# A change to a kernel

A Trainium2 kernel in raw Bass. Each change is traced through the code before it is run; then its result is given, and at the end why.

## The inputs

From the reference program:

~~~python
D_MODEL = 1024
BATCH = 1
SEQ = 256
DEPTH = 2
N_MEM = 256
N_EVEN = (DEPTH + 1) // 2
N_ODD = DEPTH // 2
EPS = 1e-6
ROPE_THETA = 10000.0
GLA_HEADS = 4
GLA_DK = D_MODEL // 16
GLA_DV = D_MODEL // 8
GLA_GATE_RANK = 16
GLA_TAU = 16.0
GLA_CHUNK = 64
SB_HEADS = 8
SB_DH = D_MODEL // 16
SB_Q_BLOCK = 128
MOBA_HEADS = 8
MOBA_DH = D_MODEL // 16
MOBA_BLOCK = 256
MOBA_TOPK = 3
MOBA_Q_BLOCK = 64
RG_WIDTH = D_MODEL // 2
RG_BLOCKS = 8
RG_BDIM = RG_WIDTH // RG_BLOCKS
RG_CONV = 4
RG_C = 8.0
XA_HEADS = 4
XA_DH = D_MODEL // 8
PEER_HEADS = 8
PEER_NKEYS = 128
PEER_N = PEER_NKEYS * PEER_NKEYS
PEER_DQ = D_MODEL // 4
PEER_TOPK = 16
PEER_T_BLOCK = 128
EVEN_WIDTHS = (GLA_HEADS * GLA_DK, GLA_HEADS * GLA_DK, GLA_HEADS * GLA_DV, GLA_HEADS * GLA_DV,
               GLA_GATE_RANK, SB_HEADS * SB_DH, SB_HEADS * SB_DH, SB_HEADS * SB_DH)
EVEN_IN = sum(EVEN_WIDTHS)
EVEN_OUT = GLA_HEADS * GLA_DV + SB_HEADS * SB_DH
ODD_IN = sum(ODD_WIDTHS)
~~~

The reference program's inputs, by name, type and shape:

~~~text
x: float32 [1, 256, 1024]
mem: float32 [1, 256, 1024]
positions: int32 [1, 256]
ev_norm: float32 [1, 1024]
ev_w_in: float32 [1, 1024, 3088]
ev_gla_gate_up: float32 [1, 16, 256]
ev_gla_gate_b: float32 [1, 256]
ev_gla_out_norm: float32 [1, 128]
ev_w_out: float32 [1, 1024, 1024]
od_norm: float32 [1, 1024]
od_w_in: float32 [1, 1024, 2560]
od_q_norm: float32 [1, 64]
od_k_norm: float32 [1, 64]
od_conv_w: float32 [1, 4, 512]
od_conv_b: float32 [1, 512]
od_gate_a_w: float32 [1, 8, 64, 64]
od_gate_a_b: float32 [1, 512]
od_gate_x_w: float32 [1, 8, 64, 64]
od_gate_x_b: float32 [1, 512]
od_lambda: float32 [1, 512]
od_w_out: float32 [1, 1024, 1024]
xa_norm: float32 [2, 1024]
xa_mem_norm: float32 [2, 1024]
xa_wq: float32 [2, 1024, 512]
xa_wkv: float32 [2, 1024, 1024]
xa_q_norm: float32 [2, 128]
xa_k_norm: float32 [2, 128]
xa_wo: float32 [2, 512, 1024]
ffn_norm: float32 [2, 1024]
peer_wq: float32 [2, 1024, 2048]
peer_subkeys: float32 [2, 8, 2, 128, 128]
peer_u: float32 [2, 16384, 1024]
peer_v: float32 [2, 16384, 1024]
~~~

## The kernel

This version passes the check below. Parts that the changes do not touch are left out, as marked.

~~~python
import math
from contextlib import ExitStack
import concourse.bass as bass
import numpy as np
from concourse import mybir
D = 1024
T = 256
M = 256
P = 128
KC = D // P
TT = T // P
LAYERS = 2
# ... lines 13 to 25 left out
EV = dict(gq=0, gk=256, gv=512, gr=1024, gg=1536, sq=1552, sk=2064, sv=2576)
OD = dict(mq=0, mk=512, mv=1024, rx=1536, rg=2048)
RING = 4
BLOCK = 4096
AHEAD_PLACES = dict(pq001=2, pq002=4, pq003=1)
HELD = dict(od_mk=2)
VECS = {}
# ... lines 33 to 41 left out
CONSTS = {}
# ... lines 43 to 47 left out
SLOTS = 8
UNITS = PAIRS * TT
DIAGS = 4
# ... lines 51 to 68 stand in the diff
MO_ORDER = (0, 2, 1, 3, 4, 6, 5, 7)
EARLY_HEADS = ((0, 1), (1, 1), (2, 2), (4, 2), (6, 2))
def tail_from(l, t):
    return LATER_FROM[t] if l else FIRST_FROM[t] + TAIL_LAG[t]
# ... lines 73 to 80 left out
def level_pairs(t):
    r = list(level_range(t))
    return [r[i:i + 2] for i in range(0, len(r), 2)]
# ... lines 84 to 89 left out
def constants():
    c = np.zeros((P, NCONST), np.float32)
    def put(name, a):
        at, n = CONSTS[name]
        c[:, at:at + n] = np.asarray(a, np.float32).reshape(P, n)
    p, f = np.arange(P)[:, None], np.arange(P)[None, :]
    put("ident", p == f)
    put("ones", np.ones((P, P)))
    put("head_ones", p // 64 == f // 64)
# ... lines 99 to 102 left out
    put("rot", rot)
    put("tri", p >= f)
    put("past", np.concatenate([p < f, np.ones((P, P)), p < f], 1))
    low = np.where(f <= p, 0.0, -1e30)
    put("causal", np.concatenate([low, np.zeros((P, P)), low], 1))
    lev = [(p // (2 * m) == f // (2 * m)) & (p % (2 * m) < m) & (f % (2 * m) >= m) for m in LEVELS[1:]]
    put("levels", np.concatenate(lev + [p == f], 1))
    put("swap", (p + 64) % P == f)
    put("iota", np.broadcast_to(np.arange(PE_K), (P, PE_K)))
    put("inv_freq", 10000.0 ** (-(np.arange(P) % 32).astype(np.float64) * 2 / MO_D))
    return c
def weight_blocks(d):
    out = []
    def rest(l, t):
        out.append((f"xq{l}{t}", d[f"xq{l}"], f"xq{l}{t}"))
        out.append((f"xo{l}{t}", d[f"xo{l}"], f"xo{l}{t}.1"))
        out.extend((f"pq{l}{t}{b}", d[f"pq{l}_{b}"], f"pq{l}{t}.{b if l or t or b else 'h'}") for b in range(4))
    for t in range(TT):
        for n in ("sq", "sk", "sv", "qk", "gv", "gr"):
            out.append((f"ev_{n}{t}", d[f"ev_{n}"], f"{n}.{t}"))
        if t == 0:
            out.append(("xv0", d["xv0"], "xv0.1"))
            out.append(("xk0", d["xk0"], "xk0.1"))
        out += [(f"out0{t}{b}", d[f"ev_out{b}"], f"out0{t}.{b}") for b in range(2)]
        rest(0, t)
    out.append(("xk1", d["xk1"], "xk1.1"))
    out.append(("xv1", d["xv1"], "xv1.1"))
    for t in range(TT):
        for n in ("rx", "mq", "mk", "mv", "rg"):
            if t == 0 or f"od_{n}" not in HELD:
                out.append((f"od_{n}{t}", d[f"od_{n}"], f"{n}.{1 if f'od_{n}' in HELD else t}"))
# ... lines 134 to 136 left out
def ring_places(blocks):
    last, uses, places = {}, {}, []
    names = [name for name, _, _ in blocks]
    early, late = names.index("xq00"), names.index("od_rx0")
    turn = 0
    for b, name in enumerate(names):
        turn = 0 if b in (early, late) else turn
# ... lines 144 to 148 left out
        places.append((s, uses.get(s, 0), last.get(s)))
        uses[s] = uses.get(s, 0) + 1
        last[s] = b
# ... lines 152 to 164 stand in the diff
        slots += [(FIRST_FROM[n] - NORM_AHEAD[n] + 1 - FIRST_FROM[0], 5 * n, f"mean_ev.{n}") for n in range(TT)]
    slots += [(s + TAIL_LAG[t], 4, n) for s, n in tail_jobs(0, t)]
    return [n for _, _, n in sorted(slots, key=lambda x: x[:2])]
def tail_jobs(l, t):
    e = f"{l}{t}"
    jobs = [(44, f"out{e}.0"), (48, f"out{e}.1"), (53, f"mean_xa{e}"), (56, f"xq{e}"), (61, f"xqn{e}"),
            (64, f"xs{e}.0"), (64, f"xs{e}.1"), (68, f"xt{e}.0"), (68, f"xt{e}.1"), (70, f"xm{e}"),
            (72, f"xo{e}.0"), (74, f"xo{e}.1"), (77, f"mean_ffn{e}"), (80, f"pq{e}.0")]
    if l == t == 0:
        jobs += [(81, f"xr{e}.0"), (81, f"xr{e}.1"), (81, f"ps{e}.0"), (82, f"pq{e}.h"), (84, f"pq{e}.1"), (85, f"ps{e}.h"),
# ... lines 175 to 181 stand in the diff
    def put(names, banks):
        for n, name in enumerate(names):
            bank[name] = banks[n % len(banks)]
            jobs.append(name)
    accumulators, front = [0, 1, 2, 3], [4, 5, 6, 7]
    for t in range(TT):
# ... lines 188 to 194 stand in the diff
                put([f"{kind}{l}.{t}.{b}" for b in range(2)], accumulators[2 * t:2 * t + 2])
    late = ["xk1.0", "xk1.1", "xkn1.0", "xkn1.1", "xv1.0", "xv1.1"]
    for t in range(TT):
        late += [f"mean_od.{t}", f"rx.{t}", f"mq.{t}", f"mk.{t}", f"ga.{t}", f"gx.{t}", f"mv.{t}", f"qn.{t}", f"kn.{t}",
                 f"rot{t}.0", f"rot{t}.1"] + [f"ms{t}.{j}" for j in range(4)] + [f"rg.{t}"]
        late += [f"mt{t}.{j}" for j in range(4)] + [f"mm.{t}"] + [n for _, n in tail_jobs(1, t)]
    put(late, front)
    uses, out = {}, {}
    for name in jobs:
# ... lines 204 to 207 left out
def trunk(nc, d, out_d):
# ... lines 209 to 215 left out
    with ExitStack() as ctx:
        def sb(name, shape, dt=F):
# ... lines 218 to 220 left out
        xT = sb("xT", [P, KC, T])
        hT = sb("hT", [P, KC, T])
        memT = sb("memT", [P, KC, M])
        mixT = sb("mixT", [P, KC, T])
        sqb = sb("sqb", [P, KC * T])
        ring = sb("ring", [P, RING, BLOCK])
        arena = sb("arena", [P, 16384])
        vecs = sb("vecs", [P, NVEC])
        cst = sb("cst", [P, NCONST])
        w_gg = sb("w_gg", [P, KC, GLA_RANK])
        gate_up = sb("gate_up", [GLA_RANK, 2 * P])
        w_rg = sb("w_rg", [P, 2, 4, P])
        cosT = sb("cosT", [P, T])
        sinT = sb("sinT", [P, T])
        kv = sb("kv", [P, 2048])
        knT = kv[:, 0:1024].rearrange("p (h m) -> p h m", m=M)
        vM = kv[:, 1024:2048].rearrange("p (m n) -> p m n", n=512)
        red = sb("red", [P, T])
        rstd = sb("rstd", [P, T])
        small = sb("small", [P, 256])
        idxT = sb("idxT", [P, T], U32)
        gateT = sb("gateT", [P, T])
        xrow = sb("xrow", [P, TT, D])
        gelus = sb("gelus", [P, SLOTS])
        gains = sb("gains", [P, SLOTS])
        iota = sb("iota_bf", [P, PE_K], BF)
        rstdh = sb("rstdh", [P, P])
        ones_row = cst[:, CONSTS["ones"][0]:CONSTS["ones"][0] + 1].to_broadcast([P, T])
        def const(name):
            at, n = CONSTS[name]
            return cst[:, at:at + n]
        def vec(name):
            at, n = VECS[name]
            return vecs[:, at:at + n]
        ident, ones, head_ones = const("ident"), const("ones"), const("head_ones")
        late = mixT[:].rearrange("p c t -> p (c t)")
# ... lines 257 to 267 left out
        slot = [arena[:, j * 2 * D:(j + 1) * 2 * D] for j in range(SLOTS)]
# ... lines 269 to 277 left out
        hh = heads_of(h_flat[:, 0:1024])
        mixh = heads_of(late[:, 0:1024])
        sqh, sqf = heads_of(sqb[:, 0:1024]), heads_of(h_flat[:, 1024:2048])
        FIRST = [(arena[:, 0:BLOCK], arena[:, BLOCK:2 * BLOCK]), (ring[:, 2, :], spare)]
        sqT = [heads_of(f[:, 1536:2048]) for f, _ in FIRST]
        skT = [heads_of(xrow[:, 1, 0:512]), heads_of(FIRST[1][0][:, 2048:2560])]
        sv = [xrow[:, 1, 512:1024], FIRST[1][0][:, 2560:3072]]
        gqk = [heads_of(f[:, 0:512]) for f, _ in FIRST]
        gv = [yrow[:, 0:512], FIRST[1][0][:, 512:1024]]
# ... lines 287 to 291 left out
        go, gsq, groot = [f[:, 2048:2560] for f, _ in FIRST], [f[:, 2560:3072] for f, _ in FIRST], [s[:, 0:512] for _, s in FIRST]
# ... lines 293 to 349 left out
        half_sq, half_root, half_ready = ([sem(f"half_{what}_{at}") for at in ("mix", "xa", "ffn")]
# ... lines 351 to 386 left out
        KIND = {"ev": 0, "od": 0, "xa": 1, "ffn": 2}
# ... lines 388 to 403 left out
        def _(sp):
            at, _ = CONSTS["levels"]
# ... lines 406 to 421 left out
            sp.dma_start(cst[:, 2 * P:at], d["consts"][:, 2 * P:at]).then_inc(in_rest, 16)
            load(2)
            load(3)
            sp.dma_start(cst[:, at:NCONST], d["consts"][:, at:NCONST]).then_inc(in_mem, 16)
# ... lines 426 to 429 left out
            for b in range(RING, len(BLOCKS)):
                load(b)
                if BLOCKS[b][0] == "out010":
                    full(sp, f"zr.1.{sb_rounds(1) - 1}")
                    sp.dma_start(masks[1], d["consts"][:, at:NCONST]).then_inc(masks_in, 16)
# ... lines 435 to 446 left out
        def _(pe):
            opened = [0] * BANKS
            clock = [FIRST_FROM[0]]
            def until(g):
                while clock[0] <= g:
                    yield
# ... lines 453 to 483 left out
            def experts(l, t, fronts, previous=None):
                acc = [job(f"acc{l}.{t}.{b}") for b in range(2)]
                if l:
                    residual_rows(t, acc)
                for k in range(PAIRS):
                    u = t * PAIRS + k
                    if u or l:
                        clock[0] = l * UNITS + u + 1
                        for f in fronts:
                            next(f, None)
                    pe.wait_ge(weighed, l * UNITS + u + 1)
                    v = slot[slot_of(u)][:, D:2 * D]
                    for b in range(2):
                        for r in range(2):
                            rows_in = slice(64 * r, 64 * r + 64)
                            col = 64 * (r ^ b)
                            last = mm(acc[b][0][col:col + 64], diag[rows_in, u % DIAGS, rows_in],
                                      v[rows_in, b * BANK:(b + 1) * BANK], l == k == 0, k == PAIRS - 1)
                            if b == 1:
                                last.then_inc(expert_mm[r], 1)
                    if previous and previous[0] == 0 and k == BACK_LAG + 1:
                        back(*previous)
                    if u == l == 0:
                        clock[0] = 1
                        for f in fronts:
                            next(f, None)
                for r in range(2):
                    pe.wait_ge(expert_mm[r], l * UNITS + (t + 1) * PAIRS)
                for o, done in acc:
                    pe.sem_inc(done, 1)
            def column_means(name, l, t):
                kind = KIND[name]
                o, done = job(f"mean_{name}{l}{t}" if kind else f"mean_{name}.{t}")
                for c in range(KC):
                    if c % 4 == 0:
                        pe.wait_ge(half_sq[kind], 2 * (2 * l + t) + c // 4 + 1)
                    last = mm(o[:, 0:P], ones, (sqf if name == "ev" else sqh)[:, c, :], c == 0, c == KC - 1)
                last.then_inc(done, 1)
            def features4(name, block_name, width, col, src, nk, beats, norm=None, between=None):
                for j in range(4):
                    yield from until(beats[j])
                    if j == 0:
                        o, done = job(name)
                        w = weights(block_name, width)
                    for k in range(nk):
                        if norm and j == 0:
                            pe.wait_ge(half_ready[norm[0]], KC * norm[1] + k + 1)
                        last = mm(o[:, j * P:(j + 1) * P], w[:, k, col + j * P:col + (j + 1) * P], src[:, k, :],
                                  k == 0, k == nk - 1)
                    if j == 3:
# ... lines 534 to 543 stand in the diff
                    last = mm(o, hh[:, k, :], w[:, k, :], k == 0, k == KC - 1)
# ... lines 545 to 569 stand in the diff
                def columns_of(i, kt):
                    c = (i * tiles + kt) * P
# ... lines 572 to 574 left out
                for p in range(sb_rounds(t) + 1):
                    mine = list(enumerate(sb_heads(t, p)))
                    if p < sb_rounds(t):
                        yield from until(g + every * p)
                        if p == 0:
                            copied(pe, f"sq.{t}", f"sk.{t}")
                        o, done = job(f"zs.{t}.{p}")
                        for i, h in mine:
# ... lines 583 to 589 stand in the diff
                        rem = soft[p % 2]
                        for i, h in mine:
                            q = sqT[t][rows_of(h), h // 2, :]
# ... lines 593 to 598 left out
                    if p:
                        pe.wait_ge(sb_wt, sb_count(t, p - 1))
                        if p == 1:
                            copied(pe, f"sv.{t}")
                        o, done = job(f"so.{t}.{p - 1}")
                        for i, h in enumerate(sb_heads(t, p - 1)):
                            for kt in range(tiles):
                                last = mm(o[rows_of(h), i * P:(i + 1) * P], sv[kt][:, h * 64:(h + 1) * 64],
                                          stick[:, columns_of(i, kt)], kt == 0, kt == t)
# ... lines 608 to 614 stand in the diff
                    last = mm(o[:, a * P:(a + 1) * P], gate_up[:, a * P:(a + 1) * P], ggT[t][0:GLA_RANK, :])
                last.then_inc(done, 1)
                def operands(i):
                    if i == len(LEVELS):
# ... lines 619 to 625 stand in the diff
                    for par in range(2):
                        r = slice(64 * par, 64 * par + 64)
                        o, done = job(f"lv.{t}.{j}.{par}")
                        for n, i in enumerate(levels):
                            q_, k_ = operands(i)
                            for a in range(2):
# ... lines 632 to 638 stand in the diff
                for h in range(4):
                    a, par = h // 2, h % 2
                    c = slice(h * P, (h + 1) * P)
                    last = mm(o[:, c], gv[t][:, c], attn[t][:, par, a, :], True, t == 0)
# ... lines 643 to 649 stand in the diff
            def memory0():
                g = FIRST_FROM[0]
                yield from until(g + 24)
# ... lines 653 to 671 left out
                for i, slots in ((0, (42, 43, 45, 47)), (1, (57, 57, 66, 70))):
                    for k in range(KC):
                        yield from until(g + slots[k // 2])
# ... lines 675 to 679 left out
            def memory1():
                at = MEMORY_FROM
                for i in range(2):
                    for j in range(2):
                        for k in range(KC):
                            if k % 4 == 0:
                                yield from until(at + 4 * i + 2 * j + k // 4)
# ... lines 687 to 694 left out
                yield from until(at + 9)
# ... lines 696 to 699 left out
                for i in range(2):
                    for k in range(KC):
                        yield from until(at + 10 + 8 * i + k)
# ... lines 703 to 708 left out
            def later(t):
                g = LATER_FROM[t]
                def beats(first):
                    return [g + first + j for j in range(4)]
                yield from until(g + 9)
                column_means("od", 1, t)
                yield from features4(f"rx.{t}", f"od_rx{t}", 512, 0, hh, KC, beats(11), (KIND["od"], 2 + t))
# ... lines 716 to 783 left out
            def tail(l, t):
                g, q = tail_from(l, t), 2 * l + t
                e = f"{l}{t}"
                def beats(first, step=1):
                    return [g + first + j // (2 if step == 0 else 1) for j in range(4)]
# ... lines 789 to 833 left out
                for b in range(2):
                    yield from features4(f"xo{e}.{b}", f"xo{e}", 1024, 512 * b, oh, XA_H, beats(72 + 2 * b, 0))
                yield from until(g + 77)
                column_means("ffn", l, t)
                def flip_rows(n):
                    o, done = job(f"xr{e}.{n}")
                    for c in range(4):
                        last = nc.tensor.transpose(o[:, c * P:(c + 1) * P], hh[:, 4 * n + c, :], ident)
                    last.then_inc(done, 1)
                def key_scores(n, part="", of=range(4)):
                    copied(pe, f"pq{e}.{part or n}")
                    if n == 0:
                        pe.wait_ge(sub_loaded, 32 * (q + 1))
                    o, done = job(f"ps{e}.{part or n}")
# ... lines 848 to 851 left out
                def first_heads():
                    w = weights(f"pq{e}0")
                    for i, part in enumerate(("0", "h")):
                        o, done = job(f"pq{e}.{part}")
                        for j in range(2):
                            for k in range(KC):
                                if i == j == 0:
                                    pe.wait_ge(half_ready[KIND["ffn"]], KC * q + k + 1)
                                c = (2 * i + j) * P
                                last = mm(o[:, c:c + P], w[:, k, c:c + P], hh[:, k, :], k == 0, k == KC - 1)
# ... lines 862 to 875 left out
                    yield
                yield from until(g + 80)
# ... lines 878 to 887 stand in the diff
                    yield from later(t)
            first = [mixer(0), breaking(0), gla(0), memory0(), tail(0, 0)]
            ahead = [mixer(1), breaking(1), gla(1), tail(0, 1), memory1(), laters()]
            for c in range(FIRST_FROM[0], 0):
                clock[0] = c + 1
                for f in first + ahead:
                    next(f, None)
# ... lines 895 to 901 stand in the diff
        def _(act):
            count = [0]
            clock = [FIRST_FROM[0]]
            def until(g):
                while clock[0] <= g:
                    yield
# ... lines 908 to 925 left out
            def squares(name, l, t, i):
                dst = (sqf if name == "ev" else sqh)[:, 4 * i:4 * i + 4, :]
                fn(dst, half(xT, t)[:, 4 * i:4 * i + 4, :], ACT.Square).then_inc(half_sq[KIND[name]], 1)
            def root(name, job_name):
# ... lines 930 to 932 left out
                fn(rstdh[:], rstdh[:], ACT.Exp, scale=-0.5).then_inc(half_root[KIND[name]], 1)
# ... lines 934 to 957 left out
            def experts(l, t, fronts, closed):
                for k in range(PAIRS):
                    u = t * PAIRS + k
                    r = u % SLOTS
                    if l == t == 0 and k in GATES_AT:
                        exponentials(*EARLY_HEADS[GATES_AT[k]], GATES_AT[k])
                    act.wait_ge(dotted, l * UNITS + u + 1)
                    fn(gelus[:, r:r + 1], dots[:, k:k + 1], ACT.Gelu).then_inc(gelu_done, 1)
                    act.wait_ge(gelu_done, l * UNITS + u + 1)
                    gates_ready(l, u)
                    fn(gains[:, r:r + 1], gelus[:, r:r + 1], ACT.Copy, scale=gateT[:, u:u + 1]).then_inc(gain_done, 1)
                    act.wait_ge(gain_done, l * UNITS + u + 1)
                    if l or u >= DIAGS:
                        taken(act, l, u - DIAGS)
                    fn(diag[:, u % DIAGS, :], ident, ACT.Copy, scale=gains[:, r:r + 1]).then_inc(weighed, 1)
                    if closed and k == BACK_LAG:
                        rows_out(*closed[-1], closed[-2] if len(closed) > 1 else None)
                    clock[0] = l * UNITS + u + 1
                    for f in fronts:
                        next(f, None)
            def mixer(t):
                g, plan = FIRST_FROM[t], PLAN[t]
                yield from until(g - NORM_AHEAD[t])
                if t == 0:
                    load_table(EXP_LN_SET)
                    act.wait_ge(in_x, 16)
                squares("ev", 0, t, 0)
# ... lines 985 to 1001 stand in the diff
                yield from until(g + plan["gr_out"])
                copy_out(f"gr.{t}", grT[t])
            def breaking(t):
                g = FIRST_FROM[t] + PLAN[t]["sb"]
                width = SB_H // sb_rounds(t) * (t + 1) * P
                def weigh(p):
                    o = full(act, f"zr.{t}.{p}")
                    if p:
                        full(act, f"so.{t}.{p - 1}")
                    fn(stick[:, 0:width], o[:, 0:width], ACT.Exp).then_inc(bank_free(f"zr.{t}.{p}"), 1)
                def soften(p):
                    o = full(act, f"zs.{t}.{p}")
                    a = soft[p % 2][:, 0:width]
                    if p >= 2:
                        full(act, f"zr.{t}.{p - 2}")
# ... lines 1017 to 1019 left out
                def mixed(p):
                    h = sb_heads(t, p)
                    r, n = slice(64 * (h[0] % 2), 64 * (h[0] % 2) + 64), len(h)
                    o = full(act, f"so.{t}.{p}")
                    fn(mixh[r, 4 + h[0] // 2:4 + h[0] // 2 + n, :], heads_of(o[r, 0:n * P]), ACT.Copy)\
                        .then_inc(bank_free(f"so.{t}.{p}"), 1)
                for p in range(sb_rounds(t) + 1):
                    yield from until(g + 2 + PLAN[t]["sb_step"] * p)
                    if t:
                        load_table(EXP_LN_SET)
                    if p:
                        weigh(p - 1)
# ... lines 1032 to 1038 stand in the diff
                yield from until(g + 26)
                copied(act, f"gate.{t}")
                link(fn(gl[t], gy[t], ACT.Abs))
# ... lines 1042 to 1044 left out
                for i, m in enumerate(LEVELS):
# ... lines 1046 to 1051 left out
                    if i == 0:
                        fn(e, e, ACT.Exp, scale=-1.0 / GLA_TAU).then_inc(decay_ready, 1)
                        continue
# ... lines 1055 to 1068 stand in the diff
                fn(groot[t], o, ACT.Ln, scale=1.0 / GLA_DV, bias=EPS).then_inc(bank_free(f"gn.{t}"), 1)
                copied(act, f"gn.{t}")
                fn(groot[t], groot[t], ACT.Exp, scale=-0.5).then_inc(gla_root, 1)
            def memory0():
                g = FIRST_FROM[0]
# ... lines 1074 to 1103 left out
            def memory1():
                at = MEMORY_FROM
                for i in range(2):
                    yield from until(at + 4 * i + 4)
                    copy_out(f"xk1.{i}", knT[:, 2 * i:2 * i + 2, :])
                    key_squares(1, i)
                yield from until(at + 10)
                load_table(EXP_LN_SET)
                key_roots(1)
                for i in range(2):
                    yield from until(at + 18 + 8 * i)
                    copy_out(f"xv1.{i}", vM[:, i, :])
            def later(t):
# ... lines 1117 to 1127 left out
                for i, name in enumerate(("mq", "mk")):
                    yield from until(g + 19 + 4 * i)
                    if i == 1:
                        act.wait_ge(lam_b, 1)
                        for j, gate in enumerate(("ga", "gx")):
                            o = full(act, f"{gate}.{t}")
# ... lines 1134 to 1136 left out
                            ins.then_inc(bank_free(f"{gate}.{t}"), 1)
# ... lines 1138 to 1180 left out
            def tail(l, t):
# ... lines 1182 to 1218 left out
                    copied(act, f"xo{e}.{i}")
                    squares("ffn", l, t, i)
                yield from until(g + 79)
# ... lines 1222 to 1228 stand in the diff
                        for i, part in enumerate(("0", "h")):
                            o = full(act, f"pq{e}.{part}")
                            fn(qph[:, 0, 2 * i:2 * i + 2, :], heads_of(o[:, 2 * i * P:2 * (i + 1) * P]), ACT.Copy)\
# ... lines 1232 to 1238 stand in the diff
                    if q and n in (1, 2):
                        copy_out(f"xr{e}.{n - 1}", xrow[:, t, (n - 1) * BANK:n * BANK])
                    if q or n:
                        copy_out(f"ps{e}.{n}", lateh[:, n * BANK:(n + 1) * BANK])
# ... lines 1243 to 1250 left out
            first = [mixer(0), breaking(0), gla(0), memory0(), tail(0, 0)]
            ahead = [mixer(1), breaking(1), gla(1), tail(0, 1), memory1(), laters()]
            for c in range(FIRST_FROM[0], 0):
                clock[0] = c + 1
                for f in first + ahead:
                    next(f, None)
# ... lines 1257 to 1263 stand in the diff
        def _(dve):
            V = nc.vector
            count = [0]
            clock = [FIRST_FROM[0]]
            def until(g):
                while clock[0] <= g:
                    yield
# ... lines 1271 to 1278 left out
            def normed(name, l, t):
                dve.wait_ge(half_root[KIND[name]], 2 * l + t + 1)
                gain = vec(f"{name}_norm" if KIND[name] == 0 else f"{name}_norm{l}")
                for c in range(KC):
                    V.scalar_tensor_tensor(hh[:, c, :], half(xT, t)[:, c, :], gain[:, c:c + 1], rstdh[:], ALU.mult, ALU.mult)\
                        .then_inc(half_ready[KIND[name]], 1)
# ... lines 1285 to 1295 left out
            def best_keys(l, t, first, n):
                in_psum = l == t == 0 and first < 4
                name = f"ps{l}{t}.{'h' if in_psum and first else first // 4}"
# ... lines 1299 to 1324 left out
            def candidates(l, first, n):
# ... lines 1326 to 1328 left out
                for a0, na, nb, at in RECTS:
# ... lines 1330 to 1413 left out
            def unit(l, u):
                landed(dve, l, u)
                ut = slot[slot_of(u)][:, 0:D]
# ... lines 1417 to 1435 left out
            def experts(l, t, fronts, closed):
                for k in range(PAIRS):
                    unit(l, t * PAIRS + k)
                    if l == t == 0 and k - GATES_LAG in GATES_AT:
                        of = GATES_AT[k - GATES_LAG]
                        softmax(0, *EARLY_HEADS[of], of)
                    if l == t == 0 and k in ROUTE_AT:
                        route_early(ROUTE_AT[k][0], 2, ROUTE_AT[k][1])
                    if closed and closed[-1][0] == 0 and k == BACK_LAG + 4:
                        add_back(*closed[-1])
                    clock[0] = l * UNITS + t * PAIRS + k + 1
                    for f in fronts:
# ... lines 1448 to 1454 stand in the diff
                else:
                    full(dve, "pq00.3")
                normed("ev", 0, t)
            def breaking(t):
                g = FIRST_FROM[t] + PLAN[t]["sb"]
# ... lines 1460 to 1465 left out
                def remain(p):
                    o = full(dve, f"zs.{t}.{p}")
                    dve.wait_ge(sb_soft, sb_count(t, p))
                    a = by_head(soft[p % 2])
                    V.scalar_tensor_tensor(a, by_head(o), 0.0, a, ALU.max, ALU.add).then_inc(bank_free(f"zs.{t}.{p}"), 1)
                    copied(dve, f"zs.{t}.{p}")
                    V.scalar_tensor_tensor(a, a, -1.0, past, ALU.mult, ALU.mult).then_inc(sb_rem, 1)
                def mask(p):
                    copied(dve, f"zr.{t}.{p}")
                    w = by_head(stick)
                    V.scalar_tensor_tensor(w, w, 1.0, past, ALU.min, ALU.mult).then_inc(sb_wt, 1)
                for p in range(sb_rounds(t) + 1):
                    yield from until(g + 3 + PLAN[t]["sb_step"] * p)
# ... lines 1479 to 1484 left out
            def gla(t):
                g = FIRST_FROM[t] + PLAN[t]["gla"]
                def operands(i):
                    m = LEVELS[i]
                    dve.wait_ge(decay_ready, decay_count(t, i))
                    if i == 0:
                        copied(dve, f"qk.{t}")
# ... lines 1492 to 1503 left out
                def scores(j, levels):
                    for par in range(2):
                        name = f"lv.{t}.{j}.{par}"
                        o = full(dve, name)
                        for n, i in enumerate(levels):
                            s = heads_of(o[:, 2 * n * P:2 * (n + 1) * P])
                            if i == 0:
                                ins = V.tensor_copy(far[t][:, par], s)
                            else:
                                mask = masks[t][:, (i - 1) * P:i * P].bitcast(I32).rearrange("p (o q) -> p o q", o=1)\
                                    .to_broadcast([P, 2, P])
                                ins = V.copy_predicated(attn[t][:, par], mask, s)
                            if i != levels[-1]:
# ... lines 1517 to 1523 stand in the diff
                    .then_inc(bank_free(f"gate.{t}"), 1)
                yield from until(g + 27)
# ... lines 1526 to 1550 left out
                todo = level_pairs(t)
                for j in range(len(todo) + 2):
                    if j < len(todo):
                        for n, i in enumerate(todo[j]):
                            yield from until(g + 31 + PLAN[t]["lv_step"] * j + n)
                            if n == 0 and j:
                                full(dve, f"lv.{t}.{j - 1}.0")
                                full(dve, f"lv.{t}.{j - 1}.1")
# ... lines 1559 to 1563 left out
                    if j >= 1 and j - 1 < len(todo):
                        yield from until(g + 33 + PLAN[t]["lv_step"] * j)
                        scores(j - 1, todo[j - 1])
                    if j == (4 if t else 2):
# ... lines 1568 to 1574 stand in the diff
            def rotary_angles():
                ang, kk, tmp = cosT[:], FIRST[0][1][:, 512:512 + T], FIRST[0][1][:, 768:768 + T]
                link(V.tensor_copy(ang, sinT[:].bitcast(I32)))
# ... lines 1578 to 1590 left out
            def memory0():
                g = FIRST_FROM[0]
# ... lines 1593 to 1597 left out
                sq = [sqb[:, c * T:(c + 1) * T] for c in range(KC)]
                link(V.tensor_tensor(red[:], sq[0], sq[1], ALU.add))
                for c in range(2, KC - 1):
                    link(V.tensor_tensor(red[:], red[:], sq[c], ALU.add))
                V.tensor_tensor(red[:], red[:], sq[KC - 1], ALU.add).then_inc(summed, 1)
# ... lines 1603 to 1624 left out
            def memory1():
                at = MEMORY_FROM
                yield from until(at + 12)
# ... lines 1628 to 1734 left out
            def tail(l, t):
# ... lines 1736 to 1741 left out
                normed("xa", l, t)
# ... lines 1743 to 1761 left out
                normed("ffn", l, t)
# ... lines 1763 to 1778 left out
            first = [mixer(0), breaking(0), gla(0), memory0(), tail(0, 0)]
            ahead = [mixer(1), breaking(1), gla(1), tail(0, 1), memory1(), laters()]
            for c in range(FIRST_FROM[0], 0):
                clock[0] = c + 1
                for f in first + ahead:
                    next(f, None)
# ... lines 1785 to 1791 stand in the diff
            V.tensor_copy(yrow[:, 0:BANK], o).then_inc(bank_free("acc1.1.0"), 1)
        @block.gpsimd
        def _(pool):
            for l in range(LAYERS):
                for u in range(UNITS):
                    if u % PE_K == 0:
                        pool.wait_ge(idx_ready, lists_ready(l, u))
                    if l == 0 and slot_of(u) == 3 * SLOTS // 4 and u < SLOTS:
                        full(pool, "pq00.2")
                    if l or u >= SLOTS:
                        taken(pool, l, u - SLOTS)
                    nc.gpsimd.indirect_dma_start(slot[slot_of(u)], None, d["experts"],
                                                 bass.IndirectOffsetOnAxis(ap=idxT[:, u:u + 1], axis=0))\
                        .then_inc(gathered[slot_of(u)], 16)
def kernel(**inputs):
# ... lines 1807 to 1811 left out
    def cols(w, at, n=512):
        return np.ascontiguousarray(w[:, at:at + n].reshape(-1, P, n).transpose(1, 0, 2))
# ... lines 1814 to 1816 left out
    def put(name, v):
        at, n = VECS[name]
        vecs[:, at:at + n] = v
    put("ev_norm", columns(a["ev_norm"][0]))
    put("od_norm", columns(a["od_norm"][0]))
    for l in range(LAYERS):
        put(f"xa_norm{l}", columns(a["xa_norm"][l]))
        put(f"xa_mem_norm{l}", columns(a["xa_mem_norm"][l]))
        put(f"ffn_norm{l}", columns(a["ffn_norm"][l]))
        put(f"xa_q_norm{l}", columns(a["xa_q_norm"][l]))
        put(f"xa_k_norm{l}", columns(a["xa_k_norm"][l]))
    put("gate_b", columns(a["ev_gla_gate_b"][0]))
    put("gla_out_norm", columns(a["ev_gla_out_norm"][0]))
    put("mo_q_norm", columns(np.concatenate([a["od_q_norm"][0]] * 2)))
    put("mo_k_norm", columns(np.concatenate([a["od_k_norm"][0]] * 2)))
    cw = a["od_conv_w"][0].reshape(RG_CONV, 4, P)
    put("conv_w", cw.transpose(2, 1, 0).reshape(P, 4 * RG_CONV))
    put("conv_b", columns(a["od_conv_b"][0]))
    put("gate_a_b", columns(a["od_gate_a_b"][0]))
    put("gate_x_b", columns(a["od_gate_x_b"][0]))
    put("lam", columns(a["od_lambda"][0]))
# ... lines 1838 to 1843 left out
    arrays = {
# ... lines 1845 to 1848 left out
        "ev_qk": cols(a["ev_w_in"][0], EV["gq"]), "ev_gv": cols(a["ev_w_in"][0], EV["gv"]),
        "ev_gg": cols(a["ev_w_in"][0], EV["gg"], GLA_RANK),
        "subkeys": np.ascontiguousarray(sub).reshape(LAYERS, PE_DQ, 16 * PE_KEYS),
        "experts": np.concatenate([a["peer_u"].reshape(-1, D), a["peer_v"].reshape(-1, D)], 1),
    }
    for n in ("sq", "sk", "sv", "gr"):
# ... lines 1855 to 1874 left out
~~~

## The check

Each version is built for the chip and then run in the instruction-level simulator with its race detector on. The run must end, and the outputs must be finite and agree with the reference within bounds. A version can fail by a data race, a semaphore race, a deadlock, NaN or inf, wrong values, a read of memory that it has not written, or a refusal by the build. The simulator fills memory that was never written with NaN and refuses most reads of bytes that still belong to an earlier tile.

## Change 1, to the kernel above

~~~diff
--- before.py
+++ after.py
@@ -51,18 +51,23 @@
 RECTS = ((0, 1, 16, 0), (1, 3, 8, 16), (4, 4, 4, 40), (8, 8, 1, 56))
 CANDS = 64
 BACK_LAG = 4
-FIRST_FROM = (-108, -4)
-NORM_AHEAD = (0, 9)
+FIRST_FROM = (-108, 0)
+NORM_AHEAD = (0, 13)
 MEMORY_FROM = 116
 LATER_FROM = (PAIRS + 8, 2 * PAIRS + 8)
 TAIL_LAG = (4, 16)
-PLAN = (dict(sq=6, sk=8, a_unit=2, sv=10, qk=14, gg=18, gate=21, gv=20, gr=24, sb=12, sb_step=4, gla=0, lv_step=2, go=0,
-             gv_out=26, gr_out=30),
-        dict(sq=6, sk=11, a_unit=1, sv=16, qk=21, gg=26, gate=29, gv=31, gr=37, sb=17, sb_step=5, gla=6, lv_step=3, go=12,
-             gv_out=36, gr_out=42))
-ROUTE_AT = {1: (2, 0), 4: (2, 1), 7: (2, 2), 10: (2, 3), 12: (4, 0), 14: (6, 0), 18: (4, 1), 20: (6, 1), 23: (4, 2),
-            25: (4, 3), 53: (6, 2), 55: (6, 3)}
-GATES_AT = {9: 2, 25: 3, 55: 4}
+PLAN = (dict(normed=6, sq=(6, 6, 7, 7), sq_out=8, sk=(8, 8, 9, 9), sk_out=11, sv=(10, 11, 12, 13), sv_out=15,
+             qk=(14, 15, 16, 17), qk_out=19, gg=(18,), gg_out=20, gate=(21,), gv=(20, 21, 22, 23), gv_out=26,
+             gr=(24, 25, 26, 27), gr_out=30, tanh=34, sb=12, sb_step=4, zr=3, mixed=5, gla=0, lv=32, lv_step=2,
+             go=43, go_out=45, gn=45, gn_out=47, out=48),
+        dict(normed=8, sq=(9, 10, 11, 12), sq_out=14, sk=(13, 14, 15, 16), sk_out=18, sv=(17, 18, 20, 21), sv_out=23,
+             qk=(22, 25, 26, 27), qk_out=29, gg=(24,), gg_out=26, gate=(27,), gv=(30, 31, 32, 35), gv_out=37,
+             gr=(36, 39, 41, 42), gr_out=44, tanh=45, sb=19, sb_step=5, zr=4, mixed=7, gla=4, lv=33, lv_step=3,
+             go=53, go_out=55, gn=56, gn_out=58, out=59))
+LAST_QUERIES = 106
+ROUTE_AT = {1: (2, 0), 3: (2, 1), 5: (2, 2), 10: (2, 3), 12: (4, 0), 14: (6, 0), 17: (4, 1), 19: (6, 1), 23: (4, 2),
+            25: (4, 3), 54: (6, 2), 56: (6, 3)}
+GATES_AT = {7: 2, 25: 3, 56: 4}
 GATES_LAG = 3
 LATER_RING = 3
 FRONT_BANKS = 4
@@ -152,13 +157,13 @@
     return places
 def first_jobs(t):
     plan = PLAN[t]
-    slots = [(plan[n], 0, n) for n in ("sq", "sk", "sv", "qk", "gg", "gv")] + [(plan["gate"], 2, "gate"), (plan["gr"], 0, "gr")]
-    slots = [(s, r, f"{n}.{t}") for s, r, n in slots]
+    slots = [(plan[n][0], 2 * (n == "gate"), f"{n}.{t}") for n in ("sq", "sk", "sv", "qk", "gg", "gv", "gate", "gr")]
     for p in range(sb_rounds(t)):
-        slots += [(plan["sb"] + at + plan["sb_step"] * p, 1, f"{n}.{t}.{p}") for at, n in ((0, "zs"), (3, "zr"), (3 + plan["sb_step"], "so"))]
-    g = plan["gla"]
-    slots += [(g + 32 + plan["lv_step"] * j, 2, f"lv.{t}.{j}.{par}") for j in range(len(level_pairs(t))) for par in range(2)]
-    slots += [(plan["go"] + 43, 2, f"go.{t}"), (plan["go"] + 45, 2, f"gn.{t}")]
+        for at, n in ((0, "zs"), (plan["zr"], "zr"), (plan["zr"] + plan["sb_step"], "so")):
+            slots.append((plan["sb"] + at + plan["sb_step"] * p, 1, f"{n}.{t}.{p}"))
+    for j in range(len(level_pairs(t))):
+        slots += [(plan["gla"] + plan["lv"] + plan["lv_step"] * j, 2, f"lv.{t}.{j}.{par}") for par in range(2)]
+    slots += [(plan["go"], 2, f"go.{t}"), (plan["gn"], 2, f"gn.{t}")]
     if t == 0:
         slots += [(24, 3, "norm_mem"), (28, 3, "xk0.0"), (30, 3, "xk0.1"), (36, 3, "xkn0.0"), (36, 3, "xkn0.1"), (42, 3, "xv0.0"),
                   (57, 3, "xv0.1")]
@@ -175,7 +180,8 @@
                  (88, f"pq{e}.2"), (89, f"ps{e}.1")]
     else:
         jobs += [(84, f"pq{e}.1"), (85, f"ps{e}.0"), (85, f"xr{e}.0"), (88, f"pq{e}.2"), (89, f"ps{e}.1"), (89, f"xr{e}.1")]
-    jobs += [(92, f"pq{e}.3"), (93, f"ps{e}.2"), (97, f"ps{e}.3")]
+    last = 92 if l or t else LAST_QUERIES
+    jobs += [(last, f"pq{e}.3"), (last + 1, f"ps{e}.2"), (last + 5, f"ps{e}.3")]
     return jobs
 def psum_jobs():
     jobs, bank = [], {}
@@ -188,7 +194,10 @@
         names = first_jobs(t)
         put([n for n in names if n.startswith("zs")], accumulators[2:3])
         put([n for n in names if n.startswith("zr")], accumulators[3:4])
-        put([n for n in names if n[:2] not in ("zs", "zr")], front + accumulators[:2] if t == 0 else front)
+        names = [n for n in names if n[:2] not in ("zs", "zr")]
+        late = ("pq00.3", "ps00.2", "ps00.3")
+        put([n for n in names if n not in late], front + accumulators[:2] if t == 0 else front)
+        put([n for n in names if n in late], front)
     for l in range(LAYERS):
         for t in range(TT):
             for kind in ("acc", "back")[:2 - l]:
@@ -534,10 +543,10 @@
                         last.then_inc(done, 1)
                     if between and j in between:
                         yield from between[j]()
-            def rows4(name, block_name, first):
+            def rows4(name, block_name, beats):
                 for k in range(KC):
                     if k % 2 == 0:
-                        yield from until(first + k // 2)
+                        yield from until(beats[k // 2])
                     if k == 0:
                         o, done = job(name)
                         w = weights(block_name)
@@ -545,25 +554,25 @@
                 last.then_inc(done, 1)
             def mixer(t):
                 g, plan = FIRST_FROM[t], PLAN[t]
-                def beats(first, per_unit=1):
-                    return [g + first + j // per_unit for j in range(4)]
+                def beats(name):
+                    return [g + slot for slot in plan[name]]
                 yield from until(g - NORM_AHEAD[t] + 1)
                 if t == 0:
                     pe.wait_ge(in_small, 32)
                 column_means("ev", 0, t)
-                yield from features4(f"sq.{t}", f"ev_sq{t}", 512, 0, hh, KC, beats(plan["sq"], plan["a_unit"]), (KIND["ev"], t))
-                yield from features4(f"sk.{t}", f"ev_sk{t}", 512, 0, hh, KC, beats(plan["sk"], plan["a_unit"]))
-                yield from rows4(f"sv.{t}", f"ev_sv{t}", g + plan["sv"])
-                yield from features4(f"qk.{t}", f"ev_qk{t}", 512, 0, hh, KC, beats(plan["qk"]))
-                yield from until(g + plan["gg"])
+                yield from features4(f"sq.{t}", f"ev_sq{t}", 512, 0, hh, KC, beats("sq"), (KIND["ev"], t))
+                yield from features4(f"sk.{t}", f"ev_sk{t}", 512, 0, hh, KC, beats("sk"))
+                yield from rows4(f"sv.{t}", f"ev_sv{t}", beats("sv"))
+                yield from features4(f"qk.{t}", f"ev_qk{t}", 512, 0, hh, KC, beats("qk"))
+                yield from until(g + plan["gg"][0])
                 if t == 0:
                     pe.wait_ge(in_gate, 32)
                 o, done = job(f"gg.{t}")
                 for k in range(KC):
                     last = mm(o[0:GLA_RANK, 0:P], w_gg[:, k, :], hh[:, k, :], k == 0, k == KC - 1)
                 last.then_inc(done, 1)
-                yield from rows4(f"gv.{t}", f"ev_gv{t}", g + plan["gv"])
-                yield from features4(f"gr.{t}", f"ev_gr{t}", 512, 0, hh, KC, beats(plan["gr"]))
+                yield from rows4(f"gv.{t}", f"ev_gv{t}", beats("gv"))
+                yield from features4(f"gr.{t}", f"ev_gr{t}", 512, 0, hh, KC, beats("gr"))
             def breaking(t):
                 g = FIRST_FROM[t] + PLAN[t]["sb"]
                 tiles, every = t + 1, PLAN[t]["sb_step"]
@@ -583,7 +592,7 @@
                             for kt in range(tiles):
                                 last = mm(o[:, columns_of(i, kt)], skT[kt][rows_of(h), h // 2, :], sqT[t][rows_of(h), h // 2, :])
                         last.then_inc(done, 1)
-                    yield from until(g + 3 + every * p)
+                    yield from until(g + PLAN[t]["zr"] + every * p)
                     if p < sb_rounds(t):
                         pe.wait_ge(sb_rem, sb_count(t, p))
                         o, done = job(f"zr.{t}.{p}")
@@ -608,7 +617,7 @@
                         last.then_inc(done, 1)
             def gla(t):
                 g = FIRST_FROM[t] + PLAN[t]["gla"]
-                yield from until(FIRST_FROM[t] + PLAN[t]["gate"])
+                yield from until(FIRST_FROM[t] + PLAN[t]["gate"][0])
                 copied(pe, f"gg.{t}")
                 o, done = job(f"gate.{t}")
                 for a in range(2):
@@ -619,7 +628,7 @@
                         return gqk[t][:, 0:2, :], gqk[t][:, 2:4, :]
                     return qs[t][:, i % 2], ks[t][:, i % 2] if i else far_keys
                 for j, levels in enumerate(level_pairs(t)):
-                    yield from until(g + 32 + PLAN[t]["lv_step"] * j)
+                    yield from until(g + PLAN[t]["lv"] + PLAN[t]["lv_step"] * j)
                     if j == 0:
                         copied(pe, f"qk.{t}")
                     pe.wait_ge(level_in, level_count(t, min(levels[-1], len(LEVELS) - 1)))
@@ -632,7 +641,7 @@
                                 c = (2 * n + a) * P
                                 last = mm(o[:, c:c + P], k_[r, a, :], q_[r, a, :])
                         last.then_inc(done, 1)
-                yield from until(FIRST_FROM[t] + PLAN[t]["go"] + 43)
+                yield from until(FIRST_FROM[t] + PLAN[t]["go"])
                 pe.wait_ge(scores_in, t + 1)
                 copied(pe, f"gv.{t}")
                 o, done = job(f"go.{t}")
@@ -643,7 +652,7 @@
                     if t:
                         last = mm(o[:, c], gv[0][:, c], far[t][:, par, a, :], False, True)
                 last.then_inc(done, 1)
-                yield from until(FIRST_FROM[t] + PLAN[t]["go"] + 45)
+                yield from until(FIRST_FROM[t] + PLAN[t]["gn"])
                 copied(pe, f"go.{t}")
                 o, done = job(f"gn.{t}")
                 mm(o, ones, gsq[t]).then_inc(done, 1)
@@ -878,10 +887,11 @@
                 if q == 0:
                     yield from first_heads()
                 for n in range(0 if q else 1, 4):
-                    yield from features4(f"pq{e}.{n}", f"pq{e}{n}", 512, 0, hh, KC, beats(80 + 4 * n),
+                    yield from features4(f"pq{e}.{n}", f"pq{e}{n}", 512, 0, hh, KC,
+                                         beats(LAST_QUERIES if q == 0 and n == 3 else 80 + 4 * n),
                                          (KIND["ffn"], q) if n == 0 else None,
                                          between={1: (lambda n=n: after(n - 1))} if n else None)
-                yield from until(g + 97)
+                yield from until(g + (97 if q else LAST_QUERIES + 5))
                 key_scores(3)
             def laters():
                 for t in range(TT):
@@ -895,7 +905,7 @@
             previous = None
             for l in range(LAYERS):
                 for t in range(TT):
-                    experts(l, t, ahead, previous)
+                    experts(l, t, first + ahead, previous)
                     previous = (l, t)
             assert sum(opened) == len(JOB)
         @block.scalar
@@ -985,17 +995,17 @@
                 squares("ev", 0, t, 1)
                 yield from until(g - NORM_AHEAD[t] + 2)
                 root("ev", f"mean_ev.{t}")
-                yield from until(g + plan["sk"] + plan["a_unit"] % 2)
+                yield from until(g + plan["sq_out"])
                 copy_out(f"sq.{t}", sqT[t], SB_D ** -0.5)
-                yield from until(g + plan["sv"] + 1)
+                yield from until(g + plan["sk_out"])
                 copy_out(f"sk.{t}", skT[t])
-                yield from until(g + plan["sv"] + 5)
+                yield from until(g + plan["sv_out"])
                 copy_out(f"sv.{t}", sv[t])
-                yield from until(g + plan["qk"] + 5)
+                yield from until(g + plan["qk_out"])
                 o = full(act, f"qk.{t}")
                 fn(gqk[t][:, 0:2, :], heads_of(o[:, 0:256]), ACT.Copy, scale=GLA_DK ** -0.5)
                 fn(gqk[t][:, 2:4, :], heads_of(o[:, 256:512]), ACT.Copy).then_inc(bank_free(f"qk.{t}"), 1)
-                yield from until(g + plan["gg"] + 2)
+                yield from until(g + plan["gg_out"])
                 copy_out(f"gg.{t}", ggT[t][0:GLA_RANK, :])
                 yield from until(g + plan["gv_out"])
                 copy_out(f"gv.{t}", gv[t])
@@ -1032,7 +1042,7 @@
                     if p < sb_rounds(t):
                         soften(p)
                     if p:
-                        yield from until(g + 5 + PLAN[t]["sb_step"] * p)
+                        yield from until(g + PLAN[t]["mixed"] + PLAN[t]["sb_step"] * p)
                         mixed(p - 1)
             def gla(t):
                 g = FIRST_FROM[t] + PLAN[t]["gla"]
@@ -1055,14 +1065,14 @@
                     e = e.rearrange("p a (n m) -> p (a n) m", m=2 * m)
                     fn(e[:, :, m:], e[:, :, m:], ACT.Exp, scale=1.0 / GLA_TAU).then_inc(decay_ready, 1)
                     fn(e[:, :, :m], e[:, :, :m], ACT.Exp, scale=-1.0 / GLA_TAU).then_inc(decay_ready, 1)
-                yield from until(FIRST_FROM[t] + PLAN[t]["gr_out"] + (1 if t else 4))
+                yield from until(FIRST_FROM[t] + PLAN[t]["tanh"])
                 copied(act, f"gr.{t}")
                 fn(gden[t], grT[t], ACT.Tanh, scale=0.5).then_inc(gla_gate, 1)
-                yield from until(FIRST_FROM[t] + PLAN[t]["go"] + 45)
+                yield from until(FIRST_FROM[t] + PLAN[t]["go_out"])
                 o = full(act, f"go.{t}")
                 link(fn(go[t], o, ACT.Copy))
                 fn(gsq[t], o, ACT.Square).then_inc(bank_free(f"go.{t}"), 1)
-                yield from until(FIRST_FROM[t] + PLAN[t]["go"] + 47)
+                yield from until(FIRST_FROM[t] + PLAN[t]["gn_out"])
                 if t:
                     load_table(EXP_LN_SET)
                 o = full(act, f"gn.{t}")
@@ -1222,7 +1232,8 @@
                 expert_table()
                 root("ffn", f"mean_ffn{e}")
                 for n in range(4):
-                    yield from until(g + 84 + 4 * n)
+                    last = LAST_QUERIES - 92 if q == 0 else 0
+                    yield from until(g + 84 + 4 * n + (last if n == 3 else 0))
                     if q or n:
                         copy_out(f"pq{e}.{n}", qph[:, n % 2])
                     else:
@@ -1232,7 +1243,7 @@
                                 .then_inc(bank_free(f"pq{e}.{part}"), 1)
                     if q == 0 and n == 1:
                         exponentials(0, 1, 0)
-                    yield from until(g + 86 + 4 * n)
+                    yield from until(g + 86 + 4 * n + (last if n >= 2 else 0))
                     if q == n == 0:
                         for b in range(2):
                             copy_out(f"xr{e}.{b}", xrow[:, t, b * BANK:(b + 1) * BANK])
@@ -1257,7 +1268,7 @@
             closed = []
             for l in range(LAYERS):
                 for t in range(TT):
-                    experts(l, t, ahead, closed)
+                    experts(l, t, first + ahead, closed)
                     closed.append((l, t))
             rows_out(*closed[-1], None)
         @block.vector
@@ -1448,7 +1459,7 @@
                         next(f, None)
             def mixer(t):
                 g = FIRST_FROM[t]
-                yield from until(g + 6)
+                yield from until(g + PLAN[t]["normed"])
                 if t == 0:
                     dve.wait_ge(in_small, 32)
                     dve.wait_ge(in_x, 16)
@@ -1517,7 +1528,7 @@
                                 link(ins)
                         ins.then_inc(bank_free(name), 1)
                         copied(dve, name)
-                yield from until(FIRST_FROM[t] + PLAN[t]["gate"] + 2)
+                yield from until(FIRST_FROM[t] + PLAN[t]["gate"][0] + 2)
                 o = full(dve, f"gate.{t}")
                 step(V.tensor_scalar(gy[t][:, 0, :], o[:, 0:P], vec("gate_b")[:, 0:1], None, ALU.add))
                 V.tensor_scalar(gy[t][:, 1, :], o[:, P:2 * P], vec("gate_b")[:, 1:2], None, ALU.add)\
@@ -1568,7 +1579,7 @@
                         dve.wait_ge(gla_gate, t + 1)
                         step(V.scalar_tensor_tensor(gden[t], gden[t], 1.0, grT[t], ALU.add, ALU.mult))
                 dve.sem_inc(scores_in, 1)
-                yield from until(FIRST_FROM[t] + PLAN[t]["go"] + 48)
+                yield from until(FIRST_FROM[t] + PLAN[t]["out"])
                 dve.wait_ge(gla_root, t + 1)
                 link(V.scalar_tensor_tensor(go[t], go[t], vec("gla_out_norm"), groot[t], ALU.mult, ALU.mult))
                 V.scalar_tensor_tensor(late[:, 0:512], go[t], 0.5, gden[t], ALU.mult, ALU.mult).then_inc(gla_out, 1)
@@ -1785,7 +1796,7 @@
             closed = []
             for l in range(LAYERS):
                 for t in range(TT):
-                    experts(l, t, ahead, closed)
+                    experts(l, t, first + ahead, closed)
                     closed.append((l, t))
             o = full(dve, "acc1.1.0")
             dve.wait_ge(stored, 32)
~~~

### Trace

1. The hunks, in order.
- Constants: `FIRST_FROM[1]` -4 to 0, `NORM_AHEAD[1]` 9 to 13, `PLAN` as explicit slots, `LAST_QUERIES = 106`, new `ROUTE_AT` and `GATES_AT`.
- `first_jobs` and `tail_jobs`: slots that order the PSUM jobs; `pq00.3`, `ps00.2`, `ps00.3` move to 106, 107, 111.
- `psum_jobs`: those three go to banks 4-7 instead of a rotation that includes 0 and 1.
- PE: `rows4`, `mixer`, `breaking`, `gla` take slots from `PLAN`; late `pq00.3`; `experts` gets `first + ahead`.
- ACT: the copies' slots; `ps00.2`, `pq00.3`, `ps00.3` copied 14 later; `first + ahead`.
- DVE: `normed`, `gate`, `out` slots; `first + ahead`.

2. Does tile 0's schedule move? Old `sq=6, a_unit=2` gave 6,6,7,7; the new tuple is the same. Old `sv+5` was 15, `qk+5` 19, `gr_out+4` 34, `go+43` 43, `go+48` 48; the new values equal them. Tile 0 is unchanged apart from its last queries, its routing and its gates.

3. Late queries on PE. `tail_from(0,0)` is -108+4 = -104, so `pq00.3` has slots 2,3,4,5, `ps00.2` follows the second beat at 3, and `key_scores(3)` waits for -104+111 = 7. These fall after the loop `for c in range(FIRST_FROM[0], 0)`. Would the generator stop being driven? `experts(l, t, first + ahead, ...)` on PE, ACT and DVE drives it on. Closed.

4. Banks. At slot 2 banks 0 and 1 hold `acc0.0.0` and `acc0.0.1`, opened by `experts` before unit 0. The three jobs now take `put([n for n in names if n in late], front)`: banks 4, 5, 6. List order is tile 0, the late three, then tile 1 beginning at `sq.1` in bank 4. PE order is `mean_ev.1` at -12 (listed within tile 0 at slot 96), late jobs at 2, 3, 7, `sq.1` at 9. The two orders agree, and removing the list's tail leaves the earlier rotation as it was up to `ps00.1`.

5. ACT for the late queries. `pq00.2` is copied at -104+92 = -12; `ps00.2` at -104+108 = 4; `pq00.3` at 6, after PE's 5; `ps00.3` at 8, after 7. `key_scores` still has `copied(pe, ...)`, and ACT's copy of `pq00.3` waits for that PE job, which is issued after `ps00.1`, so the reuse of `qph[:, 1]` is in PE order and waited. The addresses of `qph` and of the subkeys are in lines left out.

6. Is `hh` overwritten while `pq00.3` reads it? DVE's `normed("ev", 0, 1)` moves to slot 8 and stands behind `full(dve, "pq00.3")`. `squares("ev",0,1)` still runs at 0-13 = -13, the old -4-9, into `sqf`, which is `h_flat[:, 1024:2048]`, disjoint from `hh`. `rstdh` is rewritten at the same -11 as before. The wait closes it.

7. Routing. Keys of heads 4,5 are in `ps00.2`, copied at 4 and used from k=12; heads 6,7 in `ps00.3`, copied at 8 and used from k=14. `mixed` for tile 1, should `lateh` share `mixT`, starts at 19+7+5 = 31; its ACT slot follows `dotted` 32, and DVE's `(6,1)` was issued at k=19. Later than the former 23 and ordered.

8. Gates of heads 2,3: exponentials move to ACT k=7, after `(2,2)` at k=5; `softmax` to DVE k=10. In DVE's `experts` the softmax line stands before `route_early`, so it now precedes `(2,3)`, which also has k=10; formerly it followed, at 12. Does softmax need part 3? The exponentials at k=9 already preceded part 3 at k=10, so the score values do not come from it. `softmax` and `route_early` bodies are left out; no printed line makes a conflict. The gate order 0 to 4 and the list order are unchanged, and gates for head 2 are wanted only at unit 32.

9. Tile 1's `qk=(22, 25, 26, 27)` with `gg=(24,)` looks inverted. PE's mixer is one sequence, so `gg.1` is issued at 27, not 24. ACT's `gg_out=26` likewise waits behind `qk_out=29`. PE's `gate.1` at 27 waits `copied(pe, "gg.1")`, hence on ACT slot 29. Is that a cycle? PE at slot 27 has clock 28, with units through 26 multiplied. ACT slot 29 has clock 30, reached after weighing unit 29, which needs `taken(act, l, 25)`: unit 25 is done. DVE must dot unit 29; through slot 28 it waits on `zs.1.1` (PE 24), ACT's soften at 26 and the exponentials from k=25. Gathering unit 29 needs unit 21 taken. All are available, and DVE's gate read at 29 comes after dotting unit 29. The wait ends, with one unit to spare.

10. Does that delay break bank order? The list is `qk` 22, `gg` 24, `gate` 27, `so.1.0` 19+4+5 = 28, `gv` 30. PE issues `gg` then `gate` at 27, as mixer precedes gla. The same sequence.

11. `breaking(1)`: zs at 19+5p, soften 21+5p, remain 22+5p, zr 23+5p, next weigh 26+5p, mask 27+5p, so 28+5p, mixed 31+5p. First trip 19,21,22,23,26,27,28,31; each producer precedes its consumer. Bank 2's zs is freed at 22+5p before 24+5p; bank 3's zr at 26+5p before 28+5p.

12. `gla(1)`: gate DVE 29, ACT 30, operands 35 and 36, lv PE 37, scores 40. tanh 45 follows `gr_out` 44. go 53, go_out 55, gn 56, gn_out 58, out 59, and `out01.0` at 16+44 = 60. In order.

13. Masks. SP issues `masks[1]` after `load(out010)` and zr.1's last round, near 38 for four rounds; DVE needs them at 40. If the load waited on `gr.1` (42) a cycle would follow; with two rotating places the predecessor two blocks back is `gv1`, finished at 35. The placement lines are left out, so nothing printed shows a cycle.

14. Ring. `pq003` at place 1 stays held until slot 5. Its successor waits for that job; tile 1's first weights are used at 9 and 13, and SP waits only for PE here. Closed.

15. Tile 1's tail shifts by 4: `ps01.3` at 16+97 = 113, copied at 114, before `MEMORY_FROM` 116. DVE's routing slots there are left out; unit 128 leaves some room.

16. Weighing: the riskiest new access is `pq00.3` reading `hh` during the units, closed by `full(dve, "pq00.3")` before `normed`. The tight wait at `gate.1` ends. The remaining doubt is the softmax placed before `(2,3)` and the hidden places of `qph` and subkeys. The forecast is a pass.

Verdict before the run: it passes the check (chance of passing: 72 in 100).

### Result

The version deadlocked.

~~~text
DeadlockException: Deadlock detected!
simulate(): machine quiescent with 41 timeline(s) still parked — deadlock:
  Core 0: PE waits for ACT, ACT waits for DVE, DVE waits for PE.
  Core 0: PE is stuck at I-1411 (Matmult, kernel.py:474): psum_free5 (Sem113) is 12
~~~

## Trying a fix

PE waits for a release of bank 5 and `psum_free5` stands at 12. With sorted `first_jobs(1)` and `front` rotating, `gate.1`, `gr.1` and `lv.1.1.0` all fall in bank 5, the last four places after `gr.1`. `gr=(36, 39, 41, 42)` opens `gr.1` at 36, finishes it at 42, and ACT frees it at 44. But `gla(1)` opens `lv.1.1.0` at 4+33+3 = 40. PE blocks there before its own beats 41 and 42; DVE likely waits at 41 for that level job, and ACT waits for DVE's dots. The change's stretched `gr` tuple set this off. A repair must let fewer than four front jobs open before the release. Opening `gr.1` at 41, behind both `lv.1.1` jobs, keeps its end and its copy in place; an earlier copy could meet hidden uses of `grT`.

~~~diff
--- before.py
+++ after.py
@@ -63,5 +63,5 @@
         dict(normed=8, sq=(9, 10, 11, 12), sq_out=14, sk=(13, 14, 15, 16), sk_out=18, sv=(17, 18, 20, 21), sv_out=23,
              qk=(22, 25, 26, 27), qk_out=29, gg=(24,), gg_out=26, gate=(27,), gv=(30, 31, 32, 35), gv_out=37,
-             gr=(36, 39, 41, 42), gr_out=44, tanh=45, sb=19, sb_step=5, zr=4, mixed=7, gla=4, lv=33, lv_step=3,
+             gr=(41, 41, 42, 42), gr_out=44, tanh=45, sb=19, sb_step=5, zr=4, mixed=7, gla=4, lv=33, lv_step=3,
              go=53, go_out=55, gn=56, gn_out=58, out=59))
 LAST_QUERIES = 106
~~~

`gr.1` sorts after `lv.1.1` and takes bank 6, freed by DVE at 40. Before ACT's copy at 44 only `so.1.3` and `lv.1.2` open, in banks 7, 4 and 5; `lv.1.3.0` reuses bank 6 at 46. The tightest new wait is `lv.1.3.1` at 46 for `mixed(3)` on ACT at 46, which needs only `so.1.3` from 43. Later banks are unchanged. Hidden buffers and the unexecuted later schedule remain the risk. Chance of passing: 80 in 100.

The patched version passed the check.

The pass confirms that opening `gr.1` at 41 ends the deadlock; no run took place on a chip. It cures the fault, giving up the spread of `gr` from 36 to 42: two beats each now fall in 41 and 42. "fewer than four front jobs open before the release" is too strict: the fourth may come due before the release if PE has issued the last beat and the release needs nothing that stands behind that fourth job. "The tightest new wait" is wrong: the patch leaves the places from `so.1.3` on as they were, so `lv.1.3.1` already waited for `mixed(3)`. "needs only `so.1.3`" omits the unit chain behind ACT's slot. The hidden `grT` uses were guessed at.

## Why change 1 failed

The rule comes from the code: over four rotating banks, the fourth job after an open one needs its bank, so PE must have issued the open job's last beat by then, and the engine that frees the bank must reach its release without anything that PE has yet to do. Change 1 broke both parts. ACT's release at 44 also stood behind PE's blocked slot 40: DVE waits for `lv.1.1.0` after unit 41, and ACT needs DVE's later dots to get to 44. Before the change, counted from `FIRST_FROM[1]`, `gr.1` ended at 40, `lv.1.1` came at 6+32+3 = 41, ACT's release at 42 and DVE's wait for `lv.1.1` at 6+31+6 = 43. A chip would hang likewise: the Trainium skill's TensorE page has MATMULs start in program order.

The trace in hindsight. Step 12 went wrong. It wrote "lv PE 37, scores 40" and "In order" without advancing to the second lv pair or comparing it with the `gr` tuple. Step 10 compared the list order only from `qk` to `gv`; no step dealt tile 1's later jobs over the four banks. Matching open order was taken to be enough, though the printed `put`, `first_jobs` and `PLAN` give both jobs' places: 9 and 13, counted from `sq.1` as 0, with `sb_rounds(1)`, whose lines are left out, taken as four.

In the kernel before the change the two jobs also shared a bank (places 10 and 14), with the lv pair one slot after gr's last beat. That margin was there to be counted.

Step 13 called `gv1` the predecessor while saying that the placement lines are left out, so that sentence was unsupported. The doubts kept in step 16 (the softmax order, `qph` and the subkeys) concern parts that the patched version keeps unchanged, and it passed; they were not the cause.

To carry over. When a change spreads one PSUM job's beats over more slots, number the jobs in the bank rotation and check that the next job on the same bank is not due on the same engine before the spread job's last beat. Check too that the engine that frees the bank can reach its release while that next job waits.
